# A change to a kernel

A Trainium2 kernel in Tile for eight cores. Each change is traced through the code before it is run; then its result is given, and at the end why.

## The inputs

From the reference program:

~~~python
D_MODEL = 1024
BATCH = 1
SEQ = 512
DEPTH = 1
HG_HEADS = 8
HG_HEAD_DIM = 128
HG_WIDTH = HG_HEADS * HG_HEAD_DIM
HG_CHUNK = 64
LRU_WIDTH = D_MODEL
LRU_HEADS = 8
LRU_HEAD_DIM = LRU_WIDTH // LRU_HEADS
LRU_CONV = 4
LRU_C = 8.0
CONV_WIDTH = D_MODEL
CONV_KERNEL = 31
N_BRANCH = 3
D_FF = 2816
MIX_COLS = (4 * HG_WIDTH) + (2 * LRU_WIDTH) + (2 * CONV_WIDTH) + (N_BRANCH * D_MODEL)
kernel_name = "hybrid_hgrn2_rglru_conformer_macaron"
_first_inputs = setup_float32
_narrow_inputs = setup_float32
~~~

## The kernel

This version passes the check below. Parts that the changes do not touch are left out, as marked.

~~~python
import ml_dtypes
import numpy as np
import concourse.bass as bass
from concourse import mybir
BF = mybir.dt.bfloat16
F32 = mybir.dt.float32
U8 = mybir.dt.uint8
AF = mybir.ActivationFunctionType
ALU = mybir.AluOpType
G8 = [list(range(8))]
P = 128
D = 1024
KT = 8
T_ = 512
NH = 2
TH = T_ // NH
TO = TH // 8
FF = 352
FFT = [(0, 128), (128, 128), (256, 96)]
LEVELS = [64, 32, 16, 8, 4, 2, 1]
R_BIN = 0
R_LCW = 11
R_LCB = 15
R_GB = 16
R_LAM = 18
R_DW = 19
R_DWB = 50
R_LNG = 51
R_LNB = 52
R_HGN = 53
R_N2 = 54
R_N3 = 62
R_N4 = 70
NROW = 78
(J_HQ, J_HF, J_HI, J_HG, J_LX, J_LG, J_CA, J_CB, J_GA, J_GB, J_GC) = range(11)
def input_shard_spec():
    return {}
def _masks():
    s = np.arange(128)[:, None]
    t = np.arange(128)[None, :]
    out = []
    for h in LEVELS:
        same = (s // (2 * h)) == (t // (2 * h))
        out.append(same & ((s & h) == 0) & ((t & h) != 0))
    out.append(s == t)
    return np.stack(out, 1).astype(np.uint8)
BANK = {
    "ps": (8, [P, 512], F32), "t": (24, [P, TH], F32), "b": (14, [P, TH], BF),
    "dd": (5, [P, 2, TH], F32), "ed": (8, [P, 2, TH], BF), "hT": (2, [P, 3, TH], BF),
    "part": (2, [P, 8, KT, TO], BF), "recv": (2, [P, 8, KT, TO], BF), "ev": (2, [P, 8, KT, TO], BF),
# ... lines 51 to 54 left out
class Op:
    def __init__(self, name, eng, us, fn, r, w, al, tab):
        self.name, self.eng, self.us, self.fn, self.tab = name, eng, us, fn, tab
        self.r, self.w = r.split(), w.split()
        self.al = [a.split(":") for a in al.split()]
        self.h = 1
def graph(K):
    ops = []
    half = [0]
    def op(name, eng, us, fn, r="", w="", al="", tab=None):
        ops.append(Op(name, eng, us, fn, r, w, al, tab))
        ops[-1].h = half[0]
    def mm(n, cols):
        return n * cols / 1950.0
    def col(r):
        return K.prm[:, r:r + 1]
    def hcol(r):
        return K.hb[:, r:r + 1]
    A_, V_, P_, C_, G_ = "ACT", "DVE", "PE", "COLL", "POOL"
    def warm():
        for i in range(16):
            K.PE.matmul(K.T("wrm")[:, 0:TH], lhsT=K.ones[:], rhs=K.zb[:], start=True, stop=True)
# ... lines 77 to 79 left out
    def xnorm(h):
        half[0] = h
        raw = h == 0
        for a in (2 * h, 2 * h + 1):
            c = slice(a, a + 1)
            if a % 2:
                op(f"xsq{a}", V_, 1.1, lambda a=a, c=c: K.V.scalar_tensor_tensor(
                    K.T(f"xs{a}")[:], K.xin[:, a], 1.0, K.xin[:, a], ALU.mult, ALU.mult, accum_out=K.ssq[:, c]),
                    f"x{a}", f"xs{a} ssq{a}", f"xs:xs{a}")
            else:
                op(f"xsq{a}", A_, 1.04, lambda a=a, c=c: K.S.activation(K.T(f"xs{a}")[:], K.xin[:, a], AF.Square, accum_out=K.ssq[:, c]),
                   f"x{a}", f"xs{a} ssq{a}", f"xs:xs{a}")
            op(f"xln{a}", A_, .2, lambda c=c: K.S.activation(K.ssq[:, c], K.ssq[:, c], AF.Ln, bias=K.eps6[:], scale=1.0 / D),
               f"ssq{a}", f"ssq{a}", tab="L")
            op(f"xex{a}", A_, .1, lambda c=c: K.S.activation(K.ssq[:, c], K.ssq[:, c], AF.Exp, scale=-0.5),
               f"ssq{a}", f"ssq{a}", tab="L")
            if raw:
                op(f"xdr{a}", V_, .2, lambda a=a, c=c: K.V.tensor_scalar(K.T(f"xdr{a}")[:, 0:P], K.ident[:], scalar1=K.ssq[:, c],
                                                                        scalar2=None, op0=ALU.mult), f"ssq{a} ident", f"xdr{a}", f"t:xdr{a}")
                op(f"xrb{a}", P_, .27, lambda a=a: K.PE.matmul(K.T("pxrb")[:, a * P:(a + 1) * P], lhsT=K.oneF[:, 0:P],
                                                               rhs=K.T(f"xdr{a}")[:, 0:P], start=(a == 0), stop=True,
                                                               skip_group_check=True), f"xdr{a}" + " pxrb" * a, "pxrb",
                   "ps:pxrb" if a == 0 else "")
            else:
                op(f"xsc{a}", V_, .4, lambda a=a, c=c: K.V.tensor_scalar(K.T(f"xs{a}")[:], K.xin[:, a], scalar1=K.ssq[:, c],
                                                                        scalar2=None, op0=ALU.mult), f"ssq{a} x{a}", f"xs{a}")
        if raw:
            op("xrc", A_, .27, lambda: K.S.copy(K.rb[:], K.T("pxrb")[:, 0:TH]), "pxrb", "rb")
        for q in range(2):
            for a in (2 * h, 2 * h + 1):
                def tr(a=a, q=q):
                    pq = K.T(f"pq{a}{q}", BF)
                    src = K.xin[:, a] if raw else K.T(f"xs{a}")[:]
                    for k in range(4):
                        kk = q * 4 + k
                        K.PE.transpose(pq[:, k * P:(k + 1) * P], src[:, kk * P:(kk + 1) * P], K.ident[:])
                def ev_v(a=a, q=q):
                    K.V.tensor_tensor(K.xnT[:, q * 4:q * 4 + 4, a * P:(a + 1) * P],
                                      K.T(f"pq{a}{q}", BF)[:, 0:512].rearrange("p (k t) -> p k t", k=4),
                                      K.g1[:, q * 4:q * 4 + 4].unsqueeze(2).to_broadcast([P, 4, P]), op=ALU.mult)
                def ev_a(a=a, q=q):
                    for k in range(4):
                        K.S.activation(K.xnT[:, q * 4 + k, a * P:(a + 1) * P], K.T(f"pq{a}{q}", BF)[:, k * P:(k + 1) * P],
                                       AF.Copy, scale=K.g1[:, q * 4 + k:q * 4 + k + 1])
                op(f"xtr{a}{q}", P_, .3, tr, f"x{a} ident" if raw else f"xs{a} ident", f"pq{a}{q}", f"ps:pq{a}{q}")
                if (a % 2 == 0) != (raw and q == 0):
                    op(f"xev{a}{q}", V_, .6, ev_v, f"pq{a}{q} g1", f"xn{h}.{q}.{a}")
                else:
                    op(f"xev{a}{q}", A_, 1.0, ev_a, f"pq{a}{q} g1", f"xn{h}.{q}.{a}")
    def ffn(t, h, rhs, xk, wi, wo, split=1, raw=False, vsum=False):
        half[0] = h
        nb = 4 if raw else 2
        tc_ = TO // split
        for j, (o, m) in enumerate(FFT):
            for kb in range(nb):
                def kin(j=j, o=o, m=m, kb=kb):
                    pg = K.T(f"pg{t}{j}")
                    for k in range(kb * KT // nb, (kb + 1) * KT // nb):
                        for g in range(2):
                            K.PE.matmul(pg[0:m, g * TH:(g + 1) * TH], lhsT=K.w1[:, k, g, o:o + m], rhs=rhs(k),
                                        start=(k == 0 and g == 0), stop=(k == KT - 1), skip_group_check=True)
# ... lines 141 to 144 left out
        for j, (o, m) in enumerate(FFT):
            sg, pg = f"sg{t}{j}", f"pg{t}{j}"
            if raw:
                op(f"{t}zr{j}", V_, .4, lambda pg=pg, j=j, m=m: K.V.tensor_tensor(
                    K.T(f"zr{t}{j}")[0:m], K.T(pg)[0:m, 0:TH], K.rb[0:m], op=ALU.mult), f"{pg} rb", f"zr{t}{j}", f"t:zr{t}{j}")
                src, sk = (lambda j=j, m=m: K.T(f"zr{t}{j}")[0:m]), f"zr{t}{j}"
            else:
                src, sk = (lambda pg=pg, m=m: K.T(pg)[0:m, 0:TH]), pg
            op(f"{t}th{j}", A_, .3, lambda sg=sg, m=m, src=src: K.S.activation(K.T(sg)[0:m], src(), AF.Silu), sk, sg, f"t:{sg}", "S")
            op(f"{t}hT{j}", V_, .4, lambda sg=sg, pg=pg, j=j, m=m: K.V.tensor_tensor(
                K.T(f"hT{t}")[0:m, j], K.T(sg)[0:m], K.T(pg)[0:m, TH:2 * TH], op=ALU.mult),
                f"{sg} {pg}", f"hT{t}.{j}", f"hT:hT{t}" if j == 0 else "")
        nf = 2 * split
        for q in range(split):
            c = t if split == 1 else f"{t}{q}"
            if split == 1:
                part = lambda c=c: K.T(f"part{c}")[:]
                recv = lambda c=c: K.T(f"recv{c}")[:]
# ... lines 163 to 167 left out
            for f2 in range(KT // nf):
                def kout(js, f2=f2, q=q, c=c):
                    po = K.T(f"po{c}{f2}")
                    w = 8 * tc_
                    for f in range(nf):
                        ft = f2 * nf + f
                        for j in js:
                            o, m = FFT[j]
                            r = K.T(f"hT{t}")[0:m, j]
                            if split > 1:
                                r = r.rearrange("p (s t) -> p s t", s=8)[:, :, q * tc_:(q + 1) * tc_]
                            K.PE.matmul(po[:, f * w:(f + 1) * w], lhsT=K.w1b[0:m, j, ft * P:(ft + 1) * P],
                                        rhs=r, start=(f == 0 and j == 0), stop=(j == 2), skip_group_check=True)
                def evac(f2=f2, q=q, c=c, part=part):
                    dst = part()[:, :, f2 * nf:(f2 + 1) * nf].rearrange("p s f t -> p f s t")
                    src = K.T(f"po{c}{f2}")[:].rearrange("p (f s t) -> p f s t", f=nf, s=8)
                    if raw:
                        for f in range(nf):
                            K.V.tensor_tensor(dst[:, f], src[:, f], K.rb[:].rearrange("p (s t) -> p s t", s=8), op=ALU.mult)
                    elif f2 % 2 == 0:
                        K.S.copy(dst, src)
                    else:
                        K.V.tensor_copy(dst, src)
                op(f"{c}oua{f2}", P_, mm(2 * nf, 8 * tc_), lambda kout=kout: kout((0, 1)), f"{wo} hT{t}.0 hT{t}.1", f"po{c}{f2}",
                   f"ps:po{c}{f2}")
                op(f"{c}oub{f2}", P_, mm(nf, 8 * tc_), lambda kout=kout: kout((2,)), f"{wo} hT{t}.2", f"po{c}{f2}")
                op(f"{c}ev{f2}", V_ if raw else (A_, V_)[f2 % 2], .8 if raw else .55, evac, f"po{c}{f2}" + " rb" * raw, f"part{c}.{f2}",
                   f"{pcl}:part{c}" if f2 == 0 else "")
            op(f"{c}a2a", C_, 2.65 if split == 1 else 1.9, lambda part=part, recv=recv: K.xchg(
                recv().rearrange("p r k t -> p r (k t)"), part().rearrange("p s k t -> p s (k t)"), "R p S f -> S p R f"),
               " ".join(f"part{c}.{i}" for i in range(KT // nf)), f"recv{c}", f"{rcl}:recv{c}")
            def sm(c=c, recv=recv):
                for r in range(8):
                    K.PE.matmul(K.T(f"pr{c}")[:, 0:KT * tc_], lhsT=K.ident[:], rhs=recv()[:, r].rearrange("p k t -> p (k t)"),
                                start=(r == 0), stop=(r == 7))
            def vs(c=c, recv=recv):
                K.V.tensor_reduce(K.T(f"pr{c}")[:, 0:KT * tc_], recv().rearrange("p r k t -> p (k t) r"),
                                  mybir.AxisListType.X, ALU.add)
            if vsum:
                op(f"{c}sum", V_, 2.2, vs, f"recv{c}", f"pr{c}", f"t:pr{c}")
            else:
                op(f"{c}sum", P_, mm(8, KT * tc_), sm, f"recv{c}", f"pr{c}", f"ps:pr{c}")
    def norm(t, h, fac, grow, last=False, q=0, split=1, lnexp=False):
        half[0] = h
        tc_ = TO // split
        n_ = KT * tc_
        k3 = lambda ap: ap.rearrange("p (k t) -> p k t", k=KT)
        x3 = lambda: k3(K.x1[:, h])[:, :, q * tc_:(q + 1) * tc_]
        i32 = mybir.dt.int32
        v, yi, y, tt = (f"n{c}{t}" for c in "viyt")
        X = f"X{h}" if split == 1 else f"X{h}{q}"
        op(f"{t}nr", V_, .4 / split + .03, lambda: K.V.scalar_tensor_tensor(x3(), k3(K.T(f"pr{t}")[:, 0:n_]), fac, x3(), ALU.mult, ALU.add),
           f"pr{t} X{h}", X)
        op(f"{t}nq", A_, .31, lambda: K.S.activation(K.T(f"sq{t}")[:, :, 0:tc_], x3(), AF.Square), X, f"sq{t}", f"s:sq{t}")
        def st():
            for k in range(KT):
                K.PE.matmul(K.T(f"pn{t}")[:, 0:tc_], lhsT=K.ones[:], rhs=K.T(f"sq{t}")[:, k, 0:tc_], start=(k == 0), stop=(k == KT - 1))
        if last:
            def stl():
                for k in range(KT):
                    K.PE.matmul(K.T(f"pn{t}")[0:tc_, 0:1], lhsT=K.T(f"sq{t}")[:, k, 0:tc_], rhs=K.ones[:, 0:1], start=(k == 0),
                                stop=(k == KT - 1))
            op(f"{t}ng", V_, .34 / split, lambda: K.V.tensor_tensor(
                K.T(f"xn{t}")[:, :, 0:tc_], x3(), K.prm[:, grow:grow + 8].unsqueeze(2).to_broadcast([P, KT, tc_]), op=ALU.mult),
               f"{X} prm", f"xn{t}", f"s:xn{t}")
            op(f"{t}ns", P_, .25, stl, f"sq{t}", f"pn{t}", f"ps:pn{t}")
            op(f"{t}n0", A_, .2, lambda: K.S.activation(K.T(y)[0:tc_, 0:1], K.T(f"pn{t}")[0:tc_, 0:1], AF.Ln, bias=K.eps6[0:tc_],
                                                      scale=1.0 / D), f"pn{t}", y, f"r:{y}", "L")
            op(f"{t}n1", A_, .15, lambda: K.S.activation(K.T(y)[0:tc_, 0:1], K.T(y)[0:tc_, 0:1], AF.Exp, scale=-0.5), y, y, "", "L")
            return
        op(f"{t}ns", P_, .25, st, f"sq{t}", f"pn{t}", f"ps:pn{t}")
        op(f"{t}ng", V_, .34 / split, lambda: K.V.tensor_tensor(
            k3(K.T(f"xg{t}")[:, 0:n_]), x3(), K.prm[:, grow:grow + 8].unsqueeze(2).to_broadcast([P, KT, tc_]), op=ALU.mult),
           f"{X} prm", f"xg{t}", f"t:xg{t}")
        T = lambda k: K.T(k)[:, 0:tc_]
# ... lines 243 to 246 left out
        else:
            op(f"{t}n0", V_, d, lambda: K.V.tensor_scalar(T(v), T(f"pn{t}"), scalar1=1.0 / D, scalar2=1e-6, op0=ALU.mult, op1=ALU.add),
               f"pn{t}", v, f"r:{v}")
            op(f"{t}n1", V_, d, lambda: K.V.tensor_scalar(T(yi).bitcast(i32), T(v).bitcast(i32), scalar1=1, scalar2=None,
                                                        op0=ALU.arith_shift_right), v, yi, f"r:{yi}")
            op(f"{t}n2", V_, d, lambda: K.V.tensor_scalar(T(y).bitcast(i32), T(yi).bitcast(i32), scalar1=-1.0, scalar2=float(0x5f3759df),
# ... lines 253 to 258 left out
        def scale():
            i = K.V.tensor_tensor(K.T(f"xn{t}")[:, :, 0:tc_], k3(K.T(f"xg{t}")[:, 0:n_]),
                                  T(y).unsqueeze(1).to_broadcast([P, KT, tc_]), op=ALU.mult)
            if t == "b":
                K.mark = i
        op(f"{t}nx", V_, .34 / split, scale, f"xg{t} {y}", f"xn{t}" + " after2" * (t == "b"), f"s:xn{t}")
        if not last:
            op(f"{t}ag", C_, 2.65, lambda: K.xchg(K.T(f"ev{t}")[:].rearrange("p r k t -> p r (k t)"),
# ... lines 267 to 270 left out
    def mixer(h, ev):
        half[0] = h
        t0 = h * TH
        sl = slice(t0, t0 + TH)
        def T(k, dt=None):
            return K.T(f"{k}{h}", dt)
        def k_(s):
            return " ".join(x[1:] if x[0] == "=" else x.replace(".", f"{h}.") if "." in x else x + str(h) for x in s.split())
        def mop(name, eng, us, fn, r="", w="", al="", tab=None):
            al = " ".join(f"{a}{h}" for a in al.split())
            op(f"{name}{h}", eng, us, fn, k_(r), k_(w), al, tab)
        def proj(name, j):
            def f():
                pj = T("p" + name)
                for k in range(KT):
                    K.PE.matmul(pj[:, 0:TH], lhsT=K.wmx[:, j, k], rhs=K.T(ev)[:, :, k], start=(k == 0), stop=(k == KT - 1))
            mop("m" + name, P_, mm(8, TH), f, f"={ev} =wmx{j}", "p" + name, "ps:p" + name)
        def act(name, dst, src, func, bias=None, scale=1.0, tab=None, us=None, al="", r="", w=""):
            s = src.split(".")[0]
            kw = {}
            def f():
                b = {} if bias is None else {"bias": bias()}
                sc = scale() if callable(scale) else scale
                o = T(dst)[:]
                i = T(s)[:, 0:TH]
                K.S.activation(o, i, func, scale=sc, **b)
            mop(name, A_, us or (.31 if bias is None else .37), f, f"{src} {r} =prm", dst, al, tab)
        V = lambda *a, **k: getattr(K.V, a[0])(*a[1:], **k)
        VP = lambda *a, **k: getattr(K.PL, a[0])(*a[1:], **k)
        proj("HF", J_HF)
        act("fa", "az", "pHF", AF.Abs, lambda: col(R_BIN + J_HF), al="t:az")
        def fm():
            i = V("tensor_scalar", T("mz")[:], T("pHF")[:, 0:TH], scalar1=col(R_BIN + J_HF), scalar2=0.0, op0=ALU.add, op1=ALU.min)
            if h == 0:
                K.mark = i
        mop("fm", V_, .4, fm, "pHF =prm", "mz" + " =after" * (h == 0), "t:mz")
        if h == 0:
# ... lines 308 to 312 left out
            for kk in range(2):
                for g in range(2):
                    op(f"ldw{kk}{g}", "SP", 2.2, lambda kk=kk, g=g: K.ldw2(kk, g), "after2", f"after2 w1_{kk}" + f" w1_{kk}x" * g)
            op("ldwb", "SP", 3, lambda: K.ldw2b(), "after2", "w1b after2")
        act("fe", "az", "az", AF.Exp, scale=-1.0, tab="L")
        act("fl", "az", "az", AF.Ln, lambda: 1.0, tab="L", us=.31)
# ... lines 319 to 330 left out
            def cu(g=q // 2, i=q % 2):
                ph = lambda k: T(k)[64 * g:64 * g + 64].rearrange("p (n i) -> p i n", i=2)[:, i]
                V("scalar_tensor_tensor", K.cux[64 * i:64 * i + 64, g, 15 + t0 // 2:15 + (t0 + TH) // 2], ph("thc"), 1.0, ph("ca"),
                  ALU.add, ALU.mult)
# ... lines 335 to 344 left out
            def vw(x, nb=nb):
                return x.rearrange("p (n c) -> p n c", n=nb)
            def s1(hh=hh, i_=i, nb=nb, pr=pr, e=e, vw=vw):
                bv, dv = vw(K.cb[:, sl]), vw(T(f"dd{pr}_")[:, e])
                (K.PL if i_ >= 2 else K.V).tensor_tensor(dv[:, :, hh:2 * hh], bv[:, :, hh:2 * hh], bv[:, :, hh - 1:hh].to_broadcast([P, nb, hh]),
                  op=ALU.subtract)
            def s2(hh=hh, i_=i, nb=nb, pr=pr, e=e, vw=vw):
                bv, dv = vw(K.cb[:, sl]), vw(T(f"dd{pr}_")[:, e])
                (K.PL if i_ >= 2 else K.V).tensor_tensor(dv[:, :, 0:hh], bv[:, :, hh - 1:hh].to_broadcast([P, nb, hh]), bv[:, :, 0:hh], op=ALU.subtract)
# ... lines 354 to 363 left out
            def vw(x, nb=nb):
                return x.rearrange("p (n c) -> p n c", n=nb)
            def m1(hh=hh, i_=i, pr=pr, e=e, vw=vw):
                o = vw(T(f"ed{pr}_")[:, e])[:, :, hh:2 * hh]
                (K.PL if i_ >= 6 else K.V).tensor_tensor(o, o, vw(K.qq[:, sl])[:, :, hh:2 * hh], op=ALU.mult)
            def m2(hh=hh, i_=i, pr=pr, e=e, vw=vw):
                o = vw(T(f"ed{pr}_")[:, e])[:, :, 0:hh]
                (K.PL if i_ >= 6 else K.V).tensor_tensor(o, o, vw(K.kk[:, sl])[:, :, 0:hh], op=ALU.mult)
# ... lines 372 to 381 left out
        def lconv():
            p = T("pLC")
            for i in range(4):
                K.PE.matmul(p[:, 0:TH], lhsT=K.dgl[:, i], rhs=K.lxp[:, t0 + i:t0 + i + TH], start=(i == 0), stop=(i == 3))
        mop("lc", P_, mm(4, TH), lconv, "lxp =dgl" + (" =lxp0" if h else ""), "pLC", "ps:pLC")
        act("lcb", "xb", "pLC", AF.Identity, lambda: col(R_LCB), al="b:xb")
        def lgate():
            for g in range(2):
                K.PE.matmul(T("plg")[:, g * TH:(g + 1) * TH], lhsT=K.gw[:, g], rhs=T("xb")[:], start=(g == 0), stop=(g == 1),
                            skip_group_check=True)
# ... lines 392 to 417 left out
        yla = lambda: K.xin[:, h * 2:h * 2 + 2].rearrange("p a (b t) -> p (a b) t", t=TH)
        mop("lag", C_, 2.65, lambda: K.xchg(yla(), T("yl")[:], "R p f -> S p R f", True), "yl", f"=x{2 * h} =x{2 * h + 1}")
        for c in range(4):
            def conv(g=c // 2, lo=(c % 2) * 8):
                for m in range(lo, lo + 8):
                    K.PE.matmul(T("pc")[:, g * P:(g + 1) * P], lhsT=K.dgc[:, g * 16 + m], rhs=K.cux[:, g, t0 // 2 + m:t0 // 2 + m + P],
                                start=(g == 0 and m == 0), stop=(m == 15), skip_group_check=True)
# ... lines 425 to 427 left out
        for q in range(4):
            def cf(g=q // 2, j=q % 2):
                dst = T("cf")[64 * g:64 * g + 64].rearrange("p (n i) -> p i n", i=2)[:, j]
                src = T("pc")[64 * j:64 * j + 64, g * P:(g + 1) * P]
                if j:
                    K.V.tensor_copy(dst, src)
                else:
                    K.S.copy(dst, src)
            mop(f"cf{q}_", (A_, V_)[q % 2], .2, cf, "pc", f"cf.{q}", "t:cf" if q == 0 else "")
        act("cc1", "cc", "cf", AF.Identity, lambda: col(R_DWB), al="b:cc", r="cf.0 cf.1 cf.2 cf.3")
        act("cc2", "csq", "cf", AF.Square, lambda: col(R_DWB), al="b:csq", r="cf.0 cf.1 cf.2 cf.3")
        def cstat():
            pst = T("pst")
            K.PE.matmul(pst[0:1, 0:TH], lhsT=K.ones[:, 0:1], rhs=T("cc")[:], start=True, stop=True, skip_group_check=True)
            K.PE.matmul(pst[0:1, TH:2 * TH], lhsT=K.ones[:, 0:1], rhs=T("csq")[:], start=False, stop=True, skip_group_check=True)
        mop("cs", P_, mm(2, TH), cstat, "cc csq", "pst", "ps:pst")
        mop("csc", A_, .5, lambda: K.S.copy(T("st")[:], T("pst")[0:1, 0:2 * TH]), "pst", "st", "st:st")
        mop("cag", C_, 1.3, lambda: K.xchg(K.sta[0:8, h], T("st")[:], "R p f -> S (R p) f", True), "st", "sta")
        def lnm():
            pm = T("pm")
            for g in range(2):
                K.PE.matmul(pm[:, g * TH:(g + 1) * TH], lhsT=K.o1024[:], rhs=K.sta[:, h, g * TH:(g + 1) * TH],
                            start=(g == 0), stop=True, skip_group_check=True)
        mop("d0", P_, 1.7, lnm, "sta", "pm", "ps:pm")
        act("d1", "mu2", "pm", AF.Square, al="t:mu2")
        mop("d2", V_, .4, lambda: V("tensor_tensor", T("mu2")[:], T("pm")[:, TH:2 * TH], T("mu2")[:], op=ALU.subtract), "pm mu2", "mu2")
        mop("d3", V_, .2, lambda: V("tensor_scalar", T("mu2")[:], T("mu2")[:], scalar1=0.0, scalar2=None, op0=ALU.max), "mu2", "mu2")
        act("d4", "mu2", "mu2", AF.Ln, lambda: K.eps5[:], 1.0, "L", .4)
        act("d5", "mu2", "mu2", AF.Exp, None, -0.5, "L")
        mop("d6", V_, .4, lambda: V("scalar_tensor_tensor", T("dl")[:], T("cf")[:], col(R_DWB), T("pm")[:, 0:TH], ALU.add, ALU.subtract),
            "cf.0 cf.1 cf.2 cf.3 pm =prm", "dl", "t:dl")
        mop("d8", V_, .34, lambda: V("tensor_tensor", T("dl")[:], T("dl")[:], T("mu2")[:], op=ALU.mult), "dl mu2", "dl")
        act("dy", "yc", "dl", AF.Silu, lambda: col(R_LNB), lambda: col(R_LNG), "S", .5, "b:yc")
        yca = lambda: T("yca")[:].rearrange("p r k t -> p r (k t)")
        mop("dag", C_, 2.65, lambda: K.xchg(yca(), T("yc")[:], "R p f -> S p R f", True), "yc", "yca", "recv:yca")
        proj("HI", J_HI)
        act("vi", "vc", "pHI", AF.Identity, lambda: col(R_BIN + J_HI), al="b:vc")
        def vtr():
            for a in range(2):
                K.PE.transpose(T("pv", BF)[:, a * P:(a + 1) * P], T("vc")[:, a * P:(a + 1) * P], K.ident[:])
# ... lines 468 to 477 left out
            def gram(i=i):
                for a in range(2):
                    asl = slice(a * P, (a + 1) * P)
                    if i < nl:
                        l_ = r_ = T(f"ed{i // 2}_")[:, i % 2, asl]
                    else:
                        l_, r_ = K.kk[:, t0 + a * P:t0 + (a + 1) * P], K.qq[:, t0 + a * P:t0 + (a + 1) * P]
                    K.PE.matmul(T(f"pg{i}_")[:, asl], lhsT=l_, rhs=r_, start=(a == 0), stop=True, skip_group_check=True)
            def pred(i=i):
                V("copy_predicated", T("sc")[:].rearrange("p (a t) -> p a t", a=2), K.masks[:, i - 1].unsqueeze(1).to_broadcast([P, 2, P]),
                  T(f"pg{i}_")[:, 0:TH].rearrange("p (a t) -> p a t", a=2))
            rd = f"ed{i // 2}_.{i % 2}a ed{i // 2}_.{i % 2}b" if i < nl else "kk qq"
            mop(f"gr{i}_", P_, mm(2, P), gram, rd, f"pg{i}_", f"ps:pg{i}_")
            def copy(i=i):
                hh = lv[i]
                sv = T("sc")[:].rearrange("p (a t) -> p a t", a=2)
                pv = T(f"pg{i}_")[:, 0:TH].rearrange("p (a t) -> p a t", a=2)
                for b in range(0, P, 2 * hh):
                    K.S.copy(sv[b:b + hh, :, b + hh:b + 2 * hh], pv[b:b + hh, :, b + hh:b + 2 * hh])
# ... lines 497 to 501 left out
            def gx():
                for a in range(2):
                    K.PE.matmul(T("pgx")[:, a * TH:(a + 1) * TH], lhsT=T("edx")[:, 0, a * P:(a + 1) * P], rhs=T("edx")[:, 1],
                                start=(a == 0), stop=True, skip_group_check=True)
            mop("grx", P_, mm(2, TH), gx, "edx.0 edx.1", "pgx", "ps:pgx")
            mop("gcx", A_, .5, lambda: K.S.copy(T("scx")[:], T("pgx")[:].rearrange("p (a t) -> p a t", a=2)), "pgx", "scx", "scx:scx")
        def oout():
            po = T("poh")
            if h == 1:
                for a in range(2):
                    K.PE.matmul(po[:, 0:TH], lhsT=K.vt[:, a], rhs=T("scx")[:, a], start=(a == 0), stop=False, skip_group_check=True)
            va = h * 2
            K.PE.matmul(po[:, P:TH], lhsT=K.vt[:, va], rhs=T("sc128_")[:], start=(h == 0), stop=False, skip_group_check=True)
            K.PE.matmul(po[:, 0:P], lhsT=K.vt[:, va], rhs=T("sc")[:, 0:P], start=False, stop=False, skip_group_check=True)
            K.PE.matmul(po[:, P:TH], lhsT=K.vt[:, va + 1], rhs=T("sc")[:, P:TH], start=False, stop=True, skip_group_check=True)
# ... lines 517 to 526 left out
        xnk = " ".join(f"=xn{hh}.{h}.{2 * hh + a}" for hh in range(2) for a in range(2))
        mop("oag", C_, 2.65, lambda: K.xchg(yha(), T("yh")[:], "R p f -> S p R f", True), "yh", "yha " + xnk)
        for n, i in enumerate((1, 2, 0)):
            j = J_GA + i
            proj(f"G{i}_", j)
            mop(f"gt{i}_", A_, .37, lambda i=i, j=j: K.S.activation(K.sgs[:, i, sl], T(f"pG{i}_")[:, 0:TH], AF.Tanh, scale=0.5,
                                                                    bias=hcol(R_BIN + j)), f"pG{i}_ =prm", f"sg{i}_", tab="S")
            def br(i=i):
                ya = (yha, yla, lambda: T("yca")[:].rearrange("p r k t -> p r (k t)"))[i]()
                for r in range(8):
                    K.PE.matmul(T(f"pb{i}_")[:, 0:TH], lhsT=K.wbr[:, i, r], rhs=ya[:, r], start=(r == 0), stop=(r == 7))
            mop(f"br{i}_", P_, mm(8, TH), br, ("yha", f"=x{2 * h} =x{2 * h + 1}", "yca")[i] + f" =wbr{i}", f"pb{i}_", f"ps:pb{i}_")
            mop(f"bm{i}_", V_, .4, lambda i=i: V("scalar_tensor_tensor", T(f"mm{i}_")[:], K.sgs[:, i, sl], 1.0, T(f"pb{i}_")[:, 0:TH],
                                                 ALU.add, ALU.mult), f"sg{i}_ pb{i}_", f"mm{i}_", f"t:mm{i}_")
            if n == 1:
                mop("ba1", V_, .34, lambda: V("tensor_tensor", T("mm1_")[:], T("mm1_")[:], T("mm2_")[:], op=ALU.add), "mm1_ mm2_", "mm1_")
            elif n == 2:
                mop("ba2", V_, .34, lambda: V("tensor_tensor", T("mg")[:], T("mm1_")[:], T("mm0_")[:], op=ALU.add), "mm1_ mm0_", "mg",
                    "b:mg")
        mop("mx", C_, 1.33, lambda: K.xchg(T("mga")[:], T("mg")[:].rearrange("p (s t) -> p s t", s=8), "R p S t -> S p R t"), "mg", "mga",
            "mga:mga")
        def wo():
            pw = K.T(f"prM{h}")
            for k in range(KT):
                for r in range(8):
                    K.PE.matmul(pw[:, k * TO:(k + 1) * TO], lhsT=K.wout[:, r, k * P:(k + 1) * P], rhs=T("mga")[:, r],
                                start=(k == 0 and r == 0), stop=(r == 7), skip_group_check=True)
        mop("wo", P_, mm(64, TO), wo, "mga =wout", "=prM" + str(h), "ps:prM")
    def fin(t, h, q=0, split=1):
        half[0] = h
        tc_ = TO // split
        def tr():
            for k in range(KT):
                K.PE.transpose(K.T(f"pf{t}", BF)[0:tc_, k * P:(k + 1) * P], K.T(f"xn{t}")[:, k, 0:tc_], K.ident[:])
        op(f"{t}ft", P_, .85, tr, f"xn{t}", f"pf{t}", f"ps:pf{t}")
        for c in range(2):
            def cp(c=c):
                dst, src = K.T(f"yo{t}")[0:tc_, c * 512:(c + 1) * 512], K.T(f"pf{t}", BF)[0:tc_, c * 512:(c + 1) * 512]
                r = K.T(f"ny{t}")[0:tc_, 0:1]
                if c:
                    K.S.activation(dst, src, AF.Copy, scale=r)
                else:
                    K.V.tensor_scalar(dst, src, scalar1=r, scalar2=None, op0=ALU.mult)
            op(f"{t}fc{c}", (V_, A_)[c], .5, cp, f"pf{t} ny{t}", f"yo{t}.{c}", f"xs:yo{t}" if c == 0 else "")
        def ya():
            if h == 0:
                return K.wmx[0:tc_, 0:8].rearrange("p j k n -> p j (k n)")
            return K.wout[q * 32:q * 32 + tc_]
        keys = " ".join(f"wmx{j}" for j in range(8)) if h == 0 else "wout" if q == 0 else ""
        op(f"{t}fg", C_, 2.65 if split == 1 else 1.9, lambda: K.xchg(ya(), K.T(f"yo{t}")[0:tc_], "R p f -> S p R f", True),
           f"yo{t}.0 yo{t}.1", f"ya{t} {keys}")
        for e in range(2 // split):
            def fo(e=e):
                w = TO // 2
                o = q * tc_ + e * w
                K.Q.dma_start(out=K.out[h * TH:(h + 1) * TH, :].rearrange("(r t) d -> t r d", t=TO)[o:o + w], in_=ya()[e * w:(e + 1) * w])
            op(f"{t}{e}fo", "COLL", .85, fo, f"ya{t}", f"out{t}{e}")
    xnorm(0)
    xnorm(1)
    ffn("a", 0, lambda k: K.xnT[:, k, 0:TH], lambda kb: f"xn0.{kb}.0 xn0.{kb}.1", "w1_", "w1b", raw=True)
    ffn("b", 1, lambda k: K.xnT[:, k, TH:T_], lambda kb: f"xn1.{kb}.2 xn1.{kb}.3", "w1_", "w1b")
    def prm1():
        K.PE.transpose(K.T("prt", BF)[:, 0:NROW], K.rows[:], K.ident[0:NROW, 0:NROW])
    op("prt", P_, .1, prm1, "rows ident", "prt", "ps:prt")
    def prm2():
        K.V.tensor_copy(K.prm[:], K.T("prt", BF)[:, 0:NROW])
        K.V.tensor_scalar(K.hb[:], K.prm[:], scalar1=0.5, scalar2=None, op0=ALU.mult)
    op("prm", V_, .3, prm2, "prt", "prm")
    def dgl():
        for i in range(4):
            K.V.tensor_scalar(K.dgl[:, i], K.ident[:], scalar1=col(R_LCW + i), scalar2=None, op0=ALU.mult)
    op("dgl", V_, .4, dgl, "prm", "dgl")
    def wtab():
        K.V.tensor_copy(K.wp[:, 1:32], K.hb[:, R_DW:R_DW + 31])
        wv = K.wp[:].rearrange("p (a b) -> p a b", b=2)
        for g in range(2):
            for i in range(2):
                for j in range(2):
                    o = 1 + i - j
                    K.V.tensor_copy(K.wt[64 * i:64 * i + 64, g, :, j], wv[64 * g:64 * g + 64, o // 2:o // 2 + 16, o % 2])
    op("wtab", V_, .7, wtab, "prm", "wtab")
    op("d64", V_, .1, lambda: K.V.tensor_add(K.d64[:], K.ident[:, 0:64], K.ident[:, 64:P]), "ident", "d64")
    for c in range(4):
        def dgp(c=c):
            K.PL.tensor_tensor(K.dgc[:, c * 8:c * 8 + 8].rearrange("p m (j c) -> p (m j) c", j=2),
                               K.d64[:].unsqueeze(1).to_broadcast([P, 16, 64]),
                               K.wt[:, c // 2, (c % 2) * 8:(c % 2) * 8 + 8].rearrange("p m j -> p (m j)").unsqueeze(2).to_broadcast([P, 16, 64]),
                               op=ALU.mult)
        op(f"dgc{c}", G_, 1.9, dgp, "wtab d64", f"dgc{c}")
    def ownx():
        for k in range(KT):
            K.PE.transpose(K.T("pxo", BF)[:, k * 64:(k + 1) * 64], K.xo[:, k * P:(k + 1) * P], K.ident[0:64, 0:64])
    op("xot", P_, .3, ownx, "xo ident", "pxo", "ps:pxo")
    for h in range(2):
        op(f"xoc{h}", V_, .4, lambda h=h: K.V.tensor_copy(
            K.x1[:, h].rearrange("p (k t) -> p k t", k=KT),
            K.T("pxo", BF)[:, 0:512].rearrange("p (k h t) -> p k h t", k=KT, h=NH)[:, :, h]), "pxo", f"X{h}")
    lam = lambda i: K.lam[:, i:i + 1]
    lm = [(A_, lambda: K.S.activation(lam(0), col(R_LAM), AF.Abs), None),
          (A_, lambda: K.S.activation(lam(0), lam(0), AF.Exp, scale=-1.0), "L"),
          (A_, lambda: K.S.activation(lam(0), lam(0), AF.Ln, bias=1.0), "L"),
          (V_, lambda: K.V.tensor_scalar(lam(1), col(R_LAM), scalar1=-1.0, scalar2=0.0, op0=ALU.mult, op1=ALU.max), None),
          (V_, lambda: K.V.tensor_add(lam(1), lam(0), lam(1)), None),
          (V_, lambda: K.V.tensor_scalar(lam(2), lam(1), scalar1=4.0, scalar2=None, op0=ALU.mult), None),
          (V_, lambda: K.V.tensor_scalar(lam(3), lam(1), scalar1=-4.0, scalar2=None, op0=ALU.mult), None)]
    for n, (e, f, tb) in enumerate(lm):
        op(f"lam{n}", e, .2 if e == A_ else .08, f, "prm lam", "lam", tab=tb)
    norm("a", 0, 0.5, R_N2, lnexp=True)
    norm("b", 1, 0.5, R_N2, lnexp=True)
    half[0] = 1
    mixer(0, "eva")
    mixer(1, "evb")
    norm("M0", 0, 0.5, R_N3, lnexp=True)
    norm("M1", 1, 0.5, R_N3, lnexp=True)
    ffn("c", 0, lambda k: K.T("evM0")[:, :, k], lambda kb: f"evM0 w1_{kb}x", "w1_", "w1b", vsum=True)
    ffn("d", 1, lambda k: K.T("evM1")[:, :, k], lambda kb: f"evM1 w1_{kb}x", "w1_", "w1b", split=2)
    norm("c", 0, 0.5, R_N4, True, lnexp=True)
    for q in range(2):
        norm(f"d{q}", 1, 0.5, R_N4, True, q, 2, lnexp=True)
    fin("c", 0)
    for q in range(2):
        fin(f"d{q}", 1, q, 2)
    return ops
class Keep:
    def __init__(self):
        self.tiles = {}
        self.mark = None
    def T(self, key, dt=None):
        t = self.tiles[key]
        return t[:].bitcast(dt) if dt is not None else t
SETS = {"!L": "natural_log_exp_and_others", "!S": "silu_and_others"}
ORDER = """
!L
sc00:0 warm:0 sc01:1 d64 xsq0:0 g1t:1 xtr00:2 g1c xtr10:0 xln0 xev00 xtr01:1 xev10 xtr11:3 xsq1:0 xex0 xev11 *3:4 ain00:2 ain01
xdr0:0 xln1 xev01 ain10:0 xex1 xrb0:3 xdr1:1 ain20:1 xrb1 ain11 xrc ain21 xsq2:0 ain02 ain03 xsq3:1 xln2 ain12 xex2 ain13 azr0:1
xln3 xsc2 ain22 xex3 xsc3 prt:3 ain23 azr1:0 xtr21:4 azr2:2 xot:5 !S ath0:3 prm xtr30:6 ahT0:0 xtr31:7 ath1:4 ath2:1 xtr20:3 xev30
ahT1 ahT2 aoua1:0 aoua0:1 wtab lam0 aoub0 !L lam1 xev20 aoua2:6 dgc0 xev21 aoub2 xev31 aev0:0 aoua3:3 aoub3 aoub1 aev2 dgc3 bin00:7
aev3 bin01 aev1 aa2a:0 bin10:0 !S bth0:1 dgc2 bhT0:0 xoc1 bin11 xoc0 dgl dgc1 asum:5 bth1:1 bhT1 bin20:7 anr ang:1 !L lam2 anq:0
lam3 lam4 ans:5 lam5 boua1:0 lam6 an0:0 an1 bin21 anx:0 aag:0 boua0:5 !S bth2:1 boua2:3 bhT2 boua3:6 boub0 boub3 bev0:0 mLG0:7 bev3
boub1 g20:1 boub2 bev1 mHF0:6 g30 bev2 g10:4 ba2a:0 mCB0:3 fm0:2 fa0:3 g40 kt0:0 ldga1 mLX0:7 kk0 g50 cbt0:5 g60 bsum:3 ldga2 !L
fe0 mCA0:6 bnr lxa0 bng:1 bnq:0 ldga0 fl0 bns:7 cai0:0 lc0:3 fs0 bn0:0 fc0 mHG0:6 bn1 lcb0:0 sa6_0:0 bnx:0 lgt0:3 sa0_0:1 sb7_0
ldbr1 cu2_0 mHQ0:7 xa1:2 bag:1 cu1_0 cu0_0 !S h10:1 sa4_0:3 cu3_0 lr0:2 sb1_0 sa7_0 mHI0:0 sa1_0 qq0 sb6_0 li0:0 ldbr2 sa5_0 ln0:5
sa2_0:4 cv0_0:7 l40:3 vi0:1 sb0_0 sa3_0 gr8_0:3 mHF1:6 sb4_0 gp8_0 sb3_0 ldbr0 sb5_0 vt0:3 cv1_0 sb2_0 fm1:0 !L la0:6 cv2_0 fa1:7
l10:2 ex2_0:0 cv3_0 ldout l20 fe1 mLX1:0 ma5_0 mb5_0 cf0_0:5 mb4_0 fl1 vv0 ma4_0 ex3_0:1 fs1 gr4_0:3 mCA1:5 cf3_0 ex0_0:2 mb7_0
gp4_0 fc1 ma7_0 ex1_0:3 mb6_0 mLG1:3 l50 ma1_0 ma6_0 mb2_0 ma3_0 cf2_0 mb1_0 cai1:0 sa6_1:4 mb0_0 cf1_0 lxa1 sa4_1:1 mCB1:1 sa0_1:0
xb1 cc20:1 sa5_1 ma2_0 sb1_1 cc10:0 sb5_1 mb3_0 ma0_0 gr6_0:0 l60 sa2_1:3 sb0_1 gr5_0:7 cs0:5 sa1_1 g21:7 gp5_0 gr7_0:4 sb2_1 lc1:2
csc0:0 l70 sa3_1 gr3_0:7 sb3_1 g11:8 mG2_0:5 gp3_0 cag0 lcb1:0 ldw00 gp7_0 g31 l80 gr2_0:4 gr00:2 d00:7 sa7_1 gp6_0 ly0:1 !S cbt1:3
kt1:4 sb7_1 gr1_0:0 cu0_1 lgt1:1 ldw01 g41 d10:6 cu1_1 sb6_1 mG0_0:3 gp1_0 gt2_0 lag0 kk1 li1:4 cu3_1 sb4_1 cu2_1 gc00:0 ldw10
ldw11 ldwb cv0_1:5 d20 gp2_0 lr1:0 l41:3 oo0:4 g51 d30 cv1_1 o10:0 g61 cv2_1 d60:4 o20:1 cv3_1 mHQ1:7 !L o30:5 cf0_1:7 o40 cf1_1
d40 mHG1:1 o50 la1:2 o60:1 ex1_1:2 mG1_0:4 oag0 cf3_1 cf2_1 d50 mb3_1 d80 mG0_1:5 mb2_1 l11:1 !S dy0:0 br0_0:2 cc11:2 dag0:0 qq1
cc21:1 ma3_1 gr8_1:7 gt1_0 gp8_1 cs1:0 ln1:4 gr3_1:6 br1_0:4 gp3_1 csc1:0 l21 gt0_0 ma2_1 br2_0:0 cag1 bm1_0:4 bm0_0:0 d01:2
bm2_0:6 !L l51 ba10 ex0_1:3 ba20:0 gr2_1:0 xe1:1 mHI1:4 d61:6 mx0:0 l61 ma1_1 mb0_1 ma0_1 d11:7 mb1_1 xp1 gr01:3 ex3_1:2 gr1_1:6
d21 wo0:7 xq1 ex2_1:3 ma7_1 l71 d31 mb6_1 vi1:0 l81 gp1_1 mb7_1 d41 ma6_1 mb5_1 gp2_1 grx1:6 ly1:1 gc01:0 vt1:4 d51 mb4_1 gr6_1:0
ma4_1 gr7_1:3 lag1 mG1_1:2 gp7_1 ma5_1 M0nr d81 gr4_1:3 gr5_1:7 !S h11:8 gp4_1 M0nq:0 gp6_1 dy1:0 gp5_1 M0ng:7 mG2_1:1 gcx1:0
dag1:0 vv1 M0ns:7 !L M0n0:0 oo1:6 br1_1:4 M0n1 o11:1 M0nx:0 *1:3 o21:7 br2_1:0 M0ag:1 o31:7 o41 o51 o61:0 !S gt1_1 *8:3 cin00:6
oag1 gt2_1 bm1_1:7 gt0_1 bm2_1:8 cin01 ba11 cth0:8 *2:3 br0_1:0 chT0:0 bm0_1:8 ba21:0 cin10:6 cin11 mx1:0 wo1:0 cth1:7 chT1 coua3:6
cin20:5 M1nr M1ng:7 M1nq:0 M1ns:0 cin21 !L M1n0:0 M1n1 coua2:0 M1nx:0 M1ag:1 coua0:4 coua1:1 !S cth2:7 chT2 *1:3 coub0 coub2 cev0:0
coub3 coub1 din00:5 cev2 cev3 cev1 din01 ca2a:0 din10:1 dth0:7 dhT0:0 din11 csum:7 din20:5 dth1:8 din21 dhT1 cnr d0oua0:1 dth2:8
cnq:0 dhT2 d0oua1:6 cng:1 d0oub0 d0oub1 d0ev0:1 d1oua0:5 d1oub0 d0ev1 d1oua1:1 d1ev0:4 d1oub1 d0a2a:2 cns:6 d1ev1 cft:5 !L cn0:0
d0sum:1 cn1 d1a2a:0 d0nr cfc0:0 d0nq:1 d0ng:0 *5:3 d0ns:1 cfc1 d1sum:6 d0n0:1 cfg d0n1 d0ft:1 d1nr d1ng:1 d1nq:2 d1ns:6 d1n0:0
d0fc0:1 d1ft:5 d1n1 d0fc1 d1fc0:2 c1fo d1fc1 c0fo d0fg d00fo d1fg d10fo
"""
def kernel(tc, ins, outs):
    nc = tc.nc
    V, S, PE, PL = nc.vector, nc.scalar, nc.tensor, nc.gpsimd
    K = Keep()
    K.nc, K.V, K.S, K.PE, K.Q, K.PL = nc, V, S, PE, nc.sync, PL
    x = ins["x"][0]
    w1i = ins["ffn1_w_in"][0]
    w1o = ins["ffn1_w_out"][0]
    w2i = ins["ffn2_w_in"][0]
    w2o = ins["ffn2_w_out"][0]
    wm = ins["w_in_mix"][0]
    out = outs[0][0]
    ident_d = nc.inline_tensor(np.eye(128).astype(ml_dtypes.bfloat16), name="ident_c")
    masks_d = nc.inline_tensor(_masks(), name="masks_c")
    with tc.sbuf_pool(name="cst", bufs=1) as cp, tc.sbuf_pool(name="wk", bufs=1) as wk, \
            tc.psum_pool(name="ps", bufs=1) as pp:
        pools = {"ps": pp}
        ident = cp.tile([P, P], BF, name="ident")
        rowsn = cp.tile([8, P], BF, name="rowsn")
        g1 = cp.tile([P, 8], F32, name="g1")
        rows = cp.tile([NROW, P], BF, name="rows")
        prm = cp.tile([P, NROW], F32, name="prm")
        xin = cp.tile([P, 4, D], BF, name="xin")
        xo = cp.tile([64, D], BF, name="xo")
        w1 = cp.tile([P, KT, 2, FF], BF, name="w1")
        w1b = cp.tile([P, 3, D], BF, name="w1b")
        wmx = cp.tile([P, 11, KT, P], BF, name="wmx")
        wbr = cp.tile([P, 3, KT, P], BF, name="wbr")
        wout = cp.tile([P, KT, D], BF, name="wout")
        w2, w2b = w1, w1b
        gw = cp.tile([P, 2, P], BF, name="gw")
        masks = cp.tile([P, 8, P], U8, name="masks")
        Q = nc.sync
        xr = x.rearrange("(a p) d -> p a d", p=P)
        loads = []
        def dep(i, j):
            tc.add_manual_dep(i.ins, j.ins.name, mybir.DependencyInfo(mybir.DependencyClass.Sync, mybir.DependencyReason.DATA),
                              reason="pace the weight loads")
        def ld(dst, src, depth=3):
            i = Q.dma_start(out=dst, in_=src)
            if K.mark is not None:
                dep(i, K.mark)
                K.mark = None
            if len(loads) >= depth:
                dep(i, loads[-depth])
            loads.append(i)
        def lrow(r, n, src):
            PL.dma_start(out=rows[r:r + n, :], in_=src)
        def chan(v):
            return v.rearrange("(c p) -> c p", p=P)
        def gds(v):
            return v[:, bass.ds(gpid * P, P)]
        def load_ffn_out(dst, src):
            ld(dst[:, 0:2, :], src[bass.ds(pid * FF, 256), :].rearrange("(j p) n -> p j n", p=P))
            ld(dst[0:96, 2, :], src[bass.ds(pid * FF + 256, 96), :])
        msp = tc.manual_schedule(engines={mybir.EngineType.SP, mybir.EngineType.Pool})
        msp.__enter__()
        Q.dma_start(out=xin[:, 0, :], in_=xr[:, 0, :])
        PL.dma_start(out=ident[:], in_=ident_d[:, :])
        Q.dma_start(out=xin[:, 1, :], in_=xr[:, 1, :])
        PL.dma_start(out=rowsn[:], in_=chan(ins["norm_ffn1"][0]))
        pid = nc.sync.partition_id()
        gpid = nc.gpsimd.partition_id()
        w1r = w1i.rearrange("(k p) n -> p k n", p=P)
        for kk, n in ((0, 2), (2, 2), (4, 4)):
            for g in range(2):
                Q.dma_start(out=w1[:, kk:kk + n, g, :], in_=w1r[:, kk:kk + n, bass.ds(pid * FF + g * 2816, FF)])
        for a in (2, 3):
            Q.dma_start(out=xin[:, a, :], in_=xr[:, a, :])
# ... lines 758 to 777 left out
        def ld_mix(j):
            for kk in (0, 4):
                ld(wmx[:, j, kk:kk + 4], wmr[:, j, kk:kk + 4, bass.ds(pid * P, P)])
        for j in (J_HF, J_CB, J_CA, J_LX, J_HQ, J_HI, J_LG, J_HG):
            ld_mix(j)
        def ld_gate(i):
            ld_mix(J_GA + i)
        def ld_br(b):
            for kk in (0, 4):
                ld(wbr[:, b, kk:kk + 4], wbrr[:, b, kk:kk + 4, bass.ds(pid * P, P)])
        def ld_out():
            for k in range(KT):
                ld(wout[:, k:k + 1], ins["w_out_mix"][0].rearrange("(k p) n -> p k n", p=P)[:, k:k + 1])
        K.ld_gate, K.ld_br, K.ld_out = ld_gate, ld_br, ld_out
        msp.__exit__(None, None, None)
        def const(name, shape, dt, val):
            t = cp.tile(shape, dt, name=name)
            V.memset(t[:], val)
            setattr(K, name, t)
        const("ones", [P, P], BF, 1.0)
        const("zb", [P, TH], BF, 0.0)
        const("oneF", [P, TH], F32, 1.0)
        const("o1024", [P, P], F32, 1.0 / 1024)
        const("eps6", [P, 1], F32, 1e-6)
        const("eps18", [P, 1], F32, 1e-18)
        const("eps5", [P, 1], F32, 1e-5)
        const("lnh", [P, 1], F32, float(np.log(0.5)))
        for name, shape, dt in (("rb", [P, TH], F32), ("xnT", [P, KT, T_], BF), ("ssq", [P, 4], F32), ("hb", [P, NROW], F32), ("lam", [P, 4], F32),
                                ("dgl", [P, 4, P], BF), ("dgc", [P, 32, P], BF), ("d64", [P, 64], BF), ("wp", [P, 34], F32), ("wt", [P, 2, 16, 2], F32), ("x1", [P, NH, KT * TO], F32),
                                ("lxp", [P, 3 + T_], BF), ("cux", [P, 2, 15 + T_ // 2], BF), ("cb", [P, T_], F32), ("hsc", [P, T_], F32),
                                ("kk", [P, T_], BF), ("qq", [P, T_], BF), ("vt", [P, 4, P], BF), ("sgs", [P, 3, T_], BF)):
            setattr(K, name, cp.tile(shape, dt, name=name))
        K.sta = cp.tile([P, NH, 2 * TH], F32, name="sta")
        PL.memset(K.sta[:], 0.0)
        V.memset(K.lxp[:, 0:3], 0.0)
        V.memset(K.cux[:, :, 0:15], 0.0)
        V.memset(K.wp[:], 0.0)
        V.memset(K.lam[:], 0.0)
        K.ident, K.rowsn, K.g1, K.rows, K.prm, K.xin, K.xo, K.w1, K.w1b = ident, rowsn, g1, rows, prm, xin, xo, w1, w1b
        K.wmx, K.wbr, K.wout, K.gw, K.masks, K.out = wmx, wbr, wout, gw, masks, out
        def xchg(dst, src, pattern, repeat=False):
            with tc.collective(replica_groups=G8, shared_outs=[dst], sems=1) as cc:
                kw = {"repeat": pattern} if repeat else {"rearrange": pattern}
                inc = cc.remote_dma_broadcast_einops(dst, src, remote_sem=cc.sems[0], **kw)
                cc.wait_inc(cc.sems[0], inc, acquire=[dst])
        K.xchg = xchg
        w2r = w2i.rearrange("(k p) n -> p k n", p=P)
        def ldw2(kk, g):
            for k in (kk * 4, kk * 4 + 2):
                ld(w1[:, k:k + 2, g, :], w2r[:, k:k + 2, bass.ds(pid * FF + g * 2816, FF)], 2)
        def ldw2b():
            for j, (o, m) in enumerate(FFT):
                ld(w1b[0:m, j, :], w2o[bass.ds(pid * FF + o, m), :], 2)
        K.ldw2, K.ldw2b = ldw2, ldw2b
        def alloc(cls, key, slot):
            n, shape, dt = BANK[cls]
            K.tiles[key] = pools.get(cls, wk).tile(shape, dt, tag=f"{cls}{slot}", name=f"{cls}{slot}")
        steps = {o.name: o for o in graph(K)}
        ORD = {mybir.EngineType.Activation, mybir.EngineType.PE, mybir.EngineType.DVE}
        with tc.manual_schedule(engines=ORD):
            for word in ORDER.split():
                if word in SETS:
                    S.preload_act_table_set(SETS[word])
                    continue
                if word[0] == "*":
                    n, slot = word[1:].split(":")
                    alloc("ps", "keep", slot)
                    for i in range(int(n)):
                        PE.matmul(K.T("keep")[:, 0:TH], lhsT=K.ones[:], rhs=K.zb[:], start=True, stop=True)
                    continue
                name, *slots = word.split(":")
                o = steps.pop(name)
                for (cls, key), s in zip(o.al, slots):
                    alloc(cls, key, s)
                o.fn()
        assert not steps
~~~

## The check

Each version is built for the chip and then run in the instruction-level simulator with its race detector on. The run must end, and the outputs must be finite and agree with the reference within bounds. A version can fail by a data race, a semaphore race, a deadlock, NaN or inf, wrong values, a read of memory that it has not written, or a refusal by the build. The simulator fills memory that was never written with NaN and refuses most reads of bytes that still belong to an earlier tile. Tile gives a tile its slot at its first write; tiles of one tag take their slots in the order in which the code first writes them, while other ready work may be reordered; a deadlock over slots is found when the kernel is built.

## Change 1, to the kernel above

~~~diff
--- before.py
+++ after.py
@@ -2,6 +2,7 @@
 import numpy as np
 import concourse.bass as bass
 from concourse import mybir
+from concourse.replica_groups import CoreAddress, get_dma_mask_from_physical, logical_to_physical_core_id
 BF = mybir.dt.bfloat16
 F32 = mybir.dt.float32
 U8 = mybir.dt.uint8
@@ -573,14 +574,14 @@
                 return K.wmx[0:tc_, 0:8].rearrange("p j k n -> p j (k n)")
             return K.wout[q * 32:q * 32 + tc_]
         keys = " ".join(f"wmx{j}" for j in range(8)) if h == 0 else "wout" if q == 0 else ""
-        op(f"{t}fg", C_, 2.65 if split == 1 else 1.9, lambda: K.xchg(ya(), K.T(f"yo{t}")[0:tc_], "R p f -> S p R f", True),
+        op(f"{t}fg", C_, 1.3 if split == 1 else 1.2, lambda: K.pairs.append((ya(), K.T(f"yo{t}")[0:tc_])),
            f"yo{t}.0 yo{t}.1", f"ya{t} {keys}")
         for e in range(2 // split):
             def fo(e=e):
                 w = TO // 2
                 o = q * tc_ + e * w
                 K.Q.dma_start(out=K.out[h * TH:(h + 1) * TH, :].rearrange("(r t) d -> t r d", t=TO)[o:o + w], in_=ya()[e * w:(e + 1) * w])
-            op(f"{t}{e}fo", "COLL", .85, fo, f"ya{t}", f"out{t}{e}")
+            op(f"{t}{e}fo", "COLL", .85, lambda fo=fo: K.outs.append(fo), f"ya{t}", f"out{t}{e}")
     xnorm(0)
     xnorm(1)
     ffn("a", 0, lambda k: K.xnT[:, k, 0:TH], lambda kb: f"xn0.{kb}.0 xn0.{kb}.1", "w1_", "w1b", raw=True)
@@ -646,6 +647,7 @@
     fin("c", 0)
     for q in range(2):
         fin(f"d{q}", 1, q, 2)
+    op("gend", "SP", .01, lambda: None, "yac yad0 yad1 yoc.0 yod0.0 yod1.0", "gend")
     return ops
 class Keep:
     def __init__(self):
@@ -676,15 +678,15 @@
 d40 mHG1:1 o50 la1:2 o60:1 ex1_1:2 mG1_0:4 oag0 cf3_1 cf2_1 d50 mb3_1 d80 mG0_1:5 mb2_1 l11:1 !S dy0:0 br0_0:2 cc11:2 dag0:0 qq1
 cc21:1 ma3_1 gr8_1:7 gt1_0 gp8_1 cs1:0 ln1:4 gr3_1:6 br1_0:4 gp3_1 csc1:0 l21 gt0_0 ma2_1 br2_0:0 cag1 bm1_0:4 bm0_0:0 d01:2
 bm2_0:6 !L l51 ba10 ex0_1:3 ba20:0 gr2_1:0 xe1:1 mHI1:4 d61:6 mx0:0 l61 ma1_1 mb0_1 ma0_1 d11:7 mb1_1 xp1 gr01:3 ex3_1:2 gr1_1:6
-d21 wo0:7 xq1 ex2_1:3 ma7_1 l71 d31 mb6_1 vi1:0 l81 gp1_1 mb7_1 d41 ma6_1 mb5_1 gp2_1 grx1:6 ly1:1 gc01:0 vt1:4 d51 mb4_1 gr6_1:0
-ma4_1 gr7_1:3 lag1 mG1_1:2 gp7_1 ma5_1 M0nr d81 gr4_1:3 gr5_1:7 !S h11:8 gp4_1 M0nq:0 gp6_1 dy1:0 gp5_1 M0ng:7 mG2_1:1 gcx1:0
-dag1:0 vv1 M0ns:7 !L M0n0:0 oo1:6 br1_1:4 M0n1 o11:1 M0nx:0 *1:3 o21:7 br2_1:0 M0ag:1 o31:7 o41 o51 o61:0 !S gt1_1 *8:3 cin00:6
-oag1 gt2_1 bm1_1:7 gt0_1 bm2_1:8 cin01 ba11 cth0:8 *2:3 br0_1:0 chT0:0 bm0_1:8 ba21:0 cin10:6 cin11 mx1:0 wo1:0 cth1:7 chT1 coua3:6
-cin20:5 M1nr M1ng:7 M1nq:0 M1ns:0 cin21 !L M1n0:0 M1n1 coua2:0 M1nx:0 M1ag:1 coua0:4 coua1:1 !S cth2:7 chT2 *1:3 coub0 coub2 cev0:0
+d21 wo0:7 xq1 ex2_1:3 ma7_1 l71 d31 mb6_1 vi1:0 l81 gp1_1 mb7_1 d41 ma6_1 mb5_1 gp2_1 grx1:6 ly1:1 gc01:0 vt1:4 d51 mb4_1 gr6_1:2
+ma4_1 gr7_1:0 lag1 mG1_1:3 gp7_1 ma5_1 M0nr d81 gr4_1:0 gr5_1:7 !S h11:8 gp4_1 M0nq:0 gp6_1 dy1:0 gp5_1 M0ng:7 mG2_1:1 gcx1:0
+dag1:0 vv1 M0ns:7 !L M0n0:0 oo1:6 br1_1:4 M0n1 o11:1 M0nx:0 *1:0 o21:7 br2_1:2 M0ag:1 o31:7 o41 o51 o61:0 !S gt1_1 *8:0 cin00:6
+oag1 gt2_1 bm1_1:7 gt0_1 bm2_1:8 cin01 ba11 cth0:8 *2:0 br0_1:2 chT0:0 bm0_1:8 ba21:0 cin10:6 cin11 mx1:0 wo1:2 cth1:7 chT1 coua3:6
+cin20:5 M1nr M1ng:7 M1nq:0 M1ns:2 cin21 !L M1n0:0 M1n1 coua2:2 M1nx:0 M1ag:1 coua0:4 coua1:1 !S cth2:7 chT2 *1:0 coub0 coub2 cev0:0
 coub3 coub1 din00:5 cev2 cev3 cev1 din01 ca2a:0 din10:1 dth0:7 dhT0:0 din11 csum:7 din20:5 dth1:8 din21 dhT1 cnr d0oua0:1 dth2:8
 cnq:0 dhT2 d0oua1:6 cng:1 d0oub0 d0oub1 d0ev0:1 d1oua0:5 d1oub0 d0ev1 d1oua1:1 d1ev0:4 d1oub1 d0a2a:2 cns:6 d1ev1 cft:5 !L cn0:0
-d0sum:1 cn1 d1a2a:0 d0nr cfc0:0 d0nq:1 d0ng:0 *5:3 d0ns:1 cfc1 d1sum:6 d0n0:1 cfg d0n1 d0ft:1 d1nr d1ng:1 d1nq:2 d1ns:6 d1n0:0
-d0fc0:1 d1ft:5 d1n1 d0fc1 d1fc0:2 c1fo d1fc1 c0fo d0fg d00fo d1fg d10fo
+d0sum:1 cn1 d1a2a:0 d0nr cfc0:0 d0nq:1 d0ng:0 *5:0 d0ns:1 cfc1 d1sum:6 d0n0:1 cfg d0n1 d0ft:1 d1nr d1ng:1 d1nq:2 d1ns:6 d1n0:0
+d0fc0:1 d1ft:5 d1n1 d0fc1 d1fc0:2 c1fo d1fc1 c0fo d0fg d00fo d1fg gend d10fo
 """
 def kernel(tc, ins, outs):
     nc = tc.nc
@@ -820,7 +822,23 @@
                 kw = {"repeat": pattern} if repeat else {"rearrange": pattern}
                 inc = cc.remote_dma_broadcast_einops(dst, src, remote_sem=cc.sems[0], **kw)
                 cc.wait_inc(cc.sems[0], inc, acquire=[dst])
+        def gath(pairs):
+            with tc.collective(replica_groups=G8, shared_outs=[d for d, _ in pairs], sems=len(pairs)) as cc:
+                for arm in tc.SwitchCoreId([mybir.EngineType.Pool], n=128):
+                    rank = arm.logical % 8
+                    to = logical_to_physical_core_id(arm.logical - rank, 0)
+                    peer = CoreAddress.from_physical(to)
+                    mask = get_dma_mask_from_physical(arm.pa.phys, to)
+                    n = sum(bin(get_dma_mask_from_physical(logical_to_physical_core_id(arm.logical - rank + r, 0), to)).count("1")
+                            for r in range(8))
+                    for (dst, src), sem in zip(pairs, cc.sems):
+                        cc.remote_dma(dst[:, rank], src, remote_sem=sem, pid=peer.pnc, routing_id=peer.rid, dma_engine_mask=mask)
+                    if rank == 0:
+                        for (dst, src), sem in zip(pairs, cc.sems):
+                            cc.wait_inc(sem, n, acquire=[dst])
+        K.gath = gath
         K.xchg = xchg
+        K.pairs, K.outs = [], []
         w2r = w2i.rearrange("(k p) n -> p k n", p=P)
         def ldw2(kk, g):
             for k in (kk * 4, kk * 4 + 2):
@@ -851,3 +869,6 @@
                     alloc(cls, key, s)
                 o.fn()
         assert not steps
+        K.gath(K.pairs)
+        for fo in K.outs:
+            fo()
~~~

### Trace

1. Hunks in order. (a) Import of `CoreAddress`, `get_dma_mask_from_physical`, `logical_to_physical_core_id`. (b) In `fin`, `{t}fg` no longer calls `K.xchg`; it appends `(ya(), yo tile)` to `K.pairs`. `{t}{e}fo` appends `fo` to `K.outs`. (c) An empty op `gend`. (d) `ORDER`: PSUM tags change for gr6_1 (0 to 2), gr7_1 (3 to 0), mG1_1 (2 to 3), gr4_1 (3 to 0), br2_1 and br0_1 (0 to 2), wo1, M1ns and coua2 (0 to 2); the `*n` fillers after M0nx go from 3 to 0; `gend` is inserted. (e) `gath`, a collective with one semaphore per pair, sending only to the core of rank 0. (f) After `assert not steps`, `K.gath(K.pairs)` and then every `fo`.

2. Tag ps2. Its holder before the change point is `d01:2`, which allocates `pm1`. Readers of pm1 are d11, d21 and d61, all printed before `gr6_1:2`. So pg6_1 can take bank 2. Its reader gp6_1 comes before `br2_1:2`. pb2_1 is read by bm2_1, printed before `br0_1:2`. pb0_1 is read by `bm0_1:8`, printed before `wo1:2`. prM1 is read by M1nr, before `M1ns:2`. pnM1 is read by M1n0, and `coua2:2` follows it in the word list; coua2's output is read by cev2, and nothing takes bank 2 after that. Every release precedes the next first write in issue order, so the chain has no cycle.

3. Tag ps0. `gr2_1:0` is read by gp2_1, before gr7_1. `gr7_1:0` is read by gp7_1, printed before `gr4_1:0`; gp4_1 comes right after `h11:8`, before the first `*1:0`. Then the fillers `*1:0`, `*8:0`, `*2:0`, `*1:0`, `*5:0` follow one another. Does any live tile share bank 0 meanwhile? br2_1, br0_1, wo1, M1ns and coua2 all left it for bank 2. None remains.

4. Tag ps3. `gr01:3` belongs to an op whose code is left out; `gc01:0`, its evident evacuation, is printed before `mG1_1:3`. pG1_1 is read by gt1_1. The fillers have moved off tag 3, so nothing waits behind it. If the hidden reader of gr01 were later than mG1_1, the old `gr7_1:3`, written at nearly the same place, would have met the same wait; the printed names give gc01 as the reader. A PE write and an ACT or DVE read of one bank are a collision by the Trainium skill's PSUM page, but each bank change here goes through a new tile, whose first write waits for the earlier tile's readers.

5. Source lifetimes. The three sends are now delayed to the end, so the three `yo` tiles must stay alive together. `cfc0:0` puts yoc in xs0, `d0fc0:1` puts yod0 in xs1, `d1fc0:2` puts yod1 in xs2. No later word allocates an xs tag. None is overwritten before `gath`. Both halves of each are written: `d0fc0` by DVE and `d0fc1` by ACT, likewise for c and d1, all before `K.gath` in program order, with ordinary tile dependencies.

6. Order of the appended lists. `K.pairs` receives cfg, then d0fg, then d1fg: three pairs. `K.outs` receives c1fo, c0fo, d00fo, d10fo. For h=1 with split=2, `range(2 // split)` yields e=0 only, so there are four stores: rows o=16 and o=0 of c, o=0 of d0, o=16 of d1. With TO=32 and w=16, all rows 0 to 31 of each half are covered. `fo` is bound with `fo=fo`, so the late call does not take the last closure. `ya` closes over the parameters of its own `fin` call, so it is not shared either.

7. Shapes in `gath`. First pair: dst is `K.wmx[0:32, 0:8]` rearranged to [32, 8, 1024]; `dst[:, rank]` is [32, 1024], and so is src. Second: `K.wout[0:16]`, [16, 8, 1024]; slice [16, 1024], src [16, 1024]. Third: `K.wout[32:48]`, same sizes. The three targets are disjoint. Rank 0 writes slot 0, rank 3 slot 3, rank 7 slot 7, matching `(r t) d -> t r d` in the store.

8. Semaphore count. For sem i on core rank 0, senders r=0..7 each use a mask computed from their own physical id to `to`; n sums the bit counts of exactly those eight masks. If each selected engine adds one, as the skill's DMA page describes for participating engines, the wait equals all increments and no more. Three pairs have three distinct semaphores, `sems=len(pairs)`, so increments of one transfer cannot satisfy another's wait. Does the remote form post one increment per mask bit? The Trainium skill does not say for it; the n calculation is written on that reading, and nothing printed contradicts it.

9. Can the remote write reach core 0 while wmx or wout is still read? `shared_outs` lists all three destinations, the same mechanism by which xchg named `[dst]`. The last readers are the mixer projections for wmx and `wo1` for wout, both far earlier on core 0; the collective's ready signals carry that order. On core 0 the stores follow `wait_inc(..., acquire=[dst])` issued by Pool, and Tile orders the SP DMA after that access. No unordered pair appears.

10. Switch arms. Only Pool branches; all arms issue three sends, and only rank 0 waits. On ranks 1 to 7 no wait exists and no increment arrives at the three semaphores, so nothing hangs there. With n=128, `logical - rank + r` never exceeds 127.

11. What do ranks 1 to 7 store? Their wmx and wout were not overwritten, so `fo` copies mixer weights to their own `out`. Those bytes were loaded (`ld_mix` for eight j, `ld_out`), hence written and finite, but not the result. If the check compares each core's output, this is a certain mismatch on seven cores. The check as stated speaks of outputs against the reference and does not say from which core. The design, with rank 0 alone receiving and waiting, supposes one core's copy is the result. This stays the principal open point.

12. Weighing. Bank moves, tile lifetimes and counts close. No new SBUF is taken. The riskiest new access is the store of `ya()` on core 0 after remote writes, closed by `cc.wait_inc(sem, n, acquire=[dst])`. Remaining danger, ranked: wrong values if ranks 1 to 7 are compared, then a builder objection to the hand-made switch. The forecast is a pass, with wrong values the main alternative.

Verdict before the run: it passes the check (chance of passing: 62 in 100).

### Result

The version passed the check.

## Why change 1 passed

A near version deadlocked:

~~~text
concourse.bass_interp.DeadlockException: Deadlock detected!
Tile xs0_2003 (needed by I-2004, InstTensorScalarPtr from kernel.py::570) is waiting for a slot of tag 'xs0' (without tag= or offset=, a tile's tag is its name) of pool 'wk' (bufs=1); all of that tag's slots are held by xs0_1931.
If the tiles on a line above must be live at the same time, raise bufs= for their tag or give some of them another tag.
Core 0, ins I-2005, InstActivation from kernel.py::568 deadlocked waiting for instruction I-2004, InstTensorScalarPtr from kernel.py::570 to complete in instruction I-2005
[cut]
~~~

From that version to this one (the hunks that bear on the fault; one other is left out):

~~~diff
--- before.py
+++ after.py
@@ -686,5 +687,5 @@
 cnq:0 dhT2 d0oua1:6 cng:1 d0oub0 d0oub1 d0ev0:1 d1oua0:5 d1oub0 d0ev1 d1oua1:1 d1ev0:4 d1oub1 d0a2a:2 cns:6 d1ev1 cft:5 !L cn0:0
 d0sum:1 cn1 d1a2a:0 d0nr cfc0:0 d0nq:1 d0ng:0 *5:0 d0ns:1 cfc1 d1sum:6 d0n0:1 cfg d0n1 d0ft:1 d1nr d1ng:1 d1nq:2 d1ns:6 d1n0:0
-d0fc0:1 d1ft:5 d1n1 d0fc1 d1fc0:0 c1fo d1fc1 c0fo d0fg d00fo d1fg d10fo
+d0fc0:1 d1ft:5 d1n1 d0fc1 d1fc0:2 c1fo d1fc1 c0fo d0fg d00fo d1fg gend d10fo
 """
 def kernel(tc, ins, outs):
~~~

Delaying the three sends makes `yoc`, `yod0` and `yod1` live together: their only reader is now `K.gath(K.pairs)`, after the whole `ORDER` loop. Pool `wk` has `bufs=1`, so each needs its own tag. The words `cfc0:0`, `d0fc0:1` and `d1fc0:2` give xs0, xs1 and xs2, and no later word takes an xs tag.

The near version had `d1fc0:0`. `yod1` then asked for xs0, which `yoc` held until the gather read it. That gather also sends `yod1`, whose first write was waiting for the slot. The message says so: xs0_2003 waits for a slot of tag 'xs0' held by xs0_1931, and InstActivation I-2005 waits behind I-2004. These are likely `d1fc0` and `d1fc1`, the two writers of `yod1`. The rule is Tile's: a tile's release depends on everything that accesses it, the gather's read included. The message itself shows only which tile still held xs0. `gend` runs `lambda: None` and changes nothing in the program.

On core 0 the stores read the buffers in `acquire=[dst]`, so they wait for `n`. On the other ranks the join pads the count, so their stores do not hang.

On a chip. No chip run of this version is shown, and a pass in the simulator leaves that open.

The trace in hindsight. The forecast was right, and step 5 decided it: three xs tags, all live until the gather.

Step 9 is false in "`wait_inc(..., acquire=[dst])` issued by Pool": by default it executes nothing; the stores themselves wait for the declared count.

Step 10 is false in "no wait exists and no increment arrives": a store after the join waits for the largest count over the arms, and the join pads ranks 1 to 7 up to it.

The pass settles, in the simulator, step 8's count by mask bits and step 11's doubt: the copies on ranks 1 to 7 did not fail the check. Step 4 leaned on a left-out op for `gr01`, and step 9's ready signals were presumed.

To carry over. When sends are postponed into one final collective, list every source tile that now stays live until it, and check that no two share a tag of a `bufs=1` pool.
